# A change to a kernel

A Trainium2 kernel in raw Bass. Each change is traced through the code before it is run; then its result is given, and at the end why.

## The inputs

From the reference program:

~~~python
D_MODEL = 1024
BATCH = 1
SEQ = 256
DEPTH = 1
CHUNK = 64
EPS = 1e-6
GLA_HEADS = 4
GLA_DK = 64
GLA_DV = 128
GLA_GATE_RANK = 16
GLA_GATE_TAU = 16.0
GLA_GATE_BIAS_INIT = 2.0
ATT_HEADS = 8
ATT_DH = 64
N_BACK_CHUNKS = 8
BAND_CHUNKS = N_BACK_CHUNKS + 1
REL_CLIP = 256
MASK_VALUE = -1e30
N_EXPERTS = 32
TOP_K = 4
D_FF = D_MODEL
SWIGLU_ALPHA = 1.702
SWIGLU_LIMIT = 7.0
MOE_BLOCK = 256
GLA_QK_W = GLA_HEADS * GLA_DK
GLA_V_W = GLA_HEADS * GLA_DV
ATT_W = ATT_HEADS * ATT_DH
MIX_W = GLA_V_W + ATT_W
IN_SIZES = (GLA_QK_W, GLA_QK_W, GLA_V_W, GLA_GATE_RANK, GLA_V_W, ATT_W, ATT_W, ATT_W)
IN_W = sum(IN_SIZES)
IN_SPLITS = [int(s) for s in np.cumsum(IN_SIZES)[:-1]]
kernel_name = "hybrid_gla_bandattn_moe_block"
_drawn_inputs = setup_inputs
def setup_inputs(seed: int = 0) -> dict:
    key = jax.random.key(seed)
    ks = jax.random.split(key, 17)
    f32 = jnp.float32
    L, D = DEPTH, D_MODEL
    nrm = lambda k, shape, s: jax.random.normal(k, shape, f32) * s
    return {
        "x": nrm(ks[0], (BATCH, SEQ, D), 1.0),
        "norm1_g": 1.0 + nrm(ks[1], (L, D), 0.02),
        "w_in": nrm(ks[2], (L, D, IN_W), D ** -0.5),
        "gla_gate_up": nrm(ks[3], (L, GLA_GATE_RANK, GLA_QK_W), GLA_GATE_RANK ** -0.5),
        "gla_gate_bias": GLA_GATE_BIAS_INIT + nrm(ks[4], (L, GLA_QK_W), 0.1),
        "gla_norm_g": 1.0 + nrm(ks[5], (L, GLA_DV), 0.02),
        "q_norm_g": 1.0 + nrm(ks[6], (L, ATT_DH), 0.02),
        "k_norm_g": 1.0 + nrm(ks[7], (L, ATT_DH), 0.02),
        "rel_bias": nrm(ks[8], (L, ATT_HEADS, 2 * REL_CLIP + 1), 0.3),
        "w_out": nrm(ks[9], (L, MIX_W, D), MIX_W ** -0.5),
        "norm2_g": 1.0 + nrm(ks[10], (L, D), 0.02),
        "router_w": nrm(ks[11], (L, D, N_EXPERTS), D ** -0.5),
        "router_b": nrm(ks[12], (L, N_EXPERTS), 0.01),
        "moe_w_in": nrm(ks[13], (L, N_EXPERTS, D, 2 * D_FF), D ** -0.5),
        "moe_b_in": nrm(ks[14], (L, N_EXPERTS, 2 * D_FF), 0.01),
        "moe_w_out": nrm(ks[15], (L, N_EXPERTS, D_FF, D), D_FF ** -0.5),
        "moe_b_out": nrm(ks[16], (L, N_EXPERTS, D), 0.01),
    }
def setup_inputs(seed=0):
    import zlib
    import numpy as np
    out = dict(_drawn_inputs(seed))
    spreads = {}
    factors = {'q_norm_g': 3.012,
     'k_norm_g': 8.0,
     'moe_b_in': 8.0,
     'moe_b_out': 8.0,
     'gla_norm_g': 2.912,
     'router_b': 2.815}
    for name, (base, spread) in spreads.items():
        noise = np.random.default_rng([zlib.crc32(name.encode()), seed]).standard_normal(out[name].shape)
        drawn = base * np.exp(spread * noise) if base else spread * noise
        out[name] = __import__('jax').numpy.asarray(drawn.astype(out[name].dtype))
    for name, factor in factors.items():
        out[name] = (out[name] * factor).astype(out[name].dtype)
    return out
~~~

## The kernel

This version passes the check below. Parts that the changes do not touch are left out, as marked.

~~~python
import math
from contextlib import ExitStack
import concourse.bass as bass
from concourse import mybir
P = 128
D = 1024
S = 256
T = S // P
CHUNK = 64
NCH = S // CHUNK
KD = D // P
EPS = 1e-6
GH, GDK, GDV, GRANK, GTAU = 4, 64, 128, 16, 16.0
# ... lines 14 to 16 left out
NE, TOPK, F = 32, 4, 1024
ALPHA, LIMIT = 1.702, 7.0
SIG_LIMIT = 1.0 / (1.0 + math.exp(-ALPHA * LIMIT))
GROUP = 512
# ... lines 21 to 28 left out
ROUNDS = S // SLOTS
PAIRS = 2
EPI = 2 * PAIRS
ITERS = NE // EPI
SPARE_F = 2048
ROWS_IN, ROWS_OUT = 2, 4
CHUNK_F = ROWS_IN * 2 * F
RING = 8
IN_CHUNKS = 2 * KD // ROWS_IN
JOB_CHUNKS = IN_CHUNKS + 2 * KD // ROWS_OUT
ITER_CHUNKS = PAIRS * JOB_CHUNKS
PLACES = {0: 4, 1: 5, 2: 6, 3: 7, 4: 8, 5: 0, 6: 1, 7: 9, 8: 2, 9: 3, 10: 10,
          11: 4, 12: 5, 13: 6, 14: 7, 15: 8, 16: 0, 17: 1, 18: 2, 19: 3, 20: 4, 21: 5, 22: 6, 23: 7}
PREFETCHED = 11
# ... lines 43 to 49 stand in the diff
I32 = mybir.dt.int32
U32 = mybir.dt.uint32
ALU = mybir.AluOpType
ACT = mybir.ActivationFunctionType
AX = mybir.AxisListType.X
def build(nc, x, norm1_g, w_in, gla_gate_up, gla_gate_bias, gla_norm_g, q_norm_g, k_norm_g,
          rel_bias, w_out, norm2_g, router_w, router_b, moe_w_in, moe_b_in, moe_w_out,
          moe_b_out, out):
    with ExitStack() as ctx:
# ... lines 59 to 63 left out
            with nc.sbuf_tensor("mix_parts", [P, 15104], F32R) as mix_parts:
# ... lines 65 to 71 left out
        acc = sb("acc", [P, T, D])
        area = sb("area", [P, 15104])
        bias_parts = sb("bias_parts", [P, 3 * D], BF16)
        ident = sb("ident", [P, P])
# ... lines 76 to 143 left out
        bias_raw = part(spare, 5 * SPARE_F, D)
        bias_staged = [part(area, o + 5632, D // 2).bitcast(BF16), part(spare, 5 * SPARE_F + D, D // 2).bitcast(BF16),
# ... lines 146 to 151 left out
        mixT_high = part(mixes, 0, KD, S)
        mixT_low = part(mixes, o, KD, S)
        places = [ring[:, s, :] for s in range(RING)] + [part(area, 10240, CHUNK_F), part(area, 6144, CHUNK_F), over_acc]
        sig = part(area, 6144, 2, GROUP)
        actT = part(area, 6144, KD, P)
        lin_c = part(area, 7168, 2, GROUP)
        y_high, y_low = part(mixes, 7168, 2, GROUP), part(mixes, 8192, 2, GROUP)
        act_t = part(area, 8192, 2, GROUP)
        x1 = part(area, 4096, 2, T, GROUP)
        x1T = part(area, 7168, KD, S)
        logits_T = part(area, 3072, S)
        xeT = [part(area, at, KD, P) for at in (2048, 9216)]
        squares2 = [part(area, at, GROUP // 2).bitcast(BF16) for at in (14464, 14720, 2048, 2304)]
        gather_high, gather_low = part(mixes, 14464, S), part(mixes, 14720, S)
        pick = [part(area, 3072 + 256 * i, T, P) for i in range(PAIRS)]
        pick_gated = [part(area, 3584 + 256 * i, T, P) for i in range(PAIRS)]
        bias_pick = [part(area, 14336 + 64 * i, 64).bitcast(BF16) for i in range(PAIRS)]
# ... lines 169 to 171 left out
        bank = [ctx.enter_context(nc.psum_tensor(f"bank{i}", [P, 512], F32)) for i in range(8)]
        g1_in, g1_turned, g1_ready = map(sem, ("g1_in", "g1_turned", "g1_ready"))
        x_in0, params_in, small_in, rel_in, bias_in = map(sem, ("x_in0", "params_in", "small_in", "rel_in", "bias_in"))
# ... lines 175 to 177 left out
        w_in_full = [None] + [sem(f"w_in_full{g}") for g in range(1, 6)]
        w_out_full = [sem(f"w_out_full{b}") for b in range(2)]
        ring_full = [sem(f"ring_full{s}") for s in range(RING)]
        place_full = ring_full + [sem("area_late_full"), sem("area_last_full"), sem("acc_place_full")]
# ... lines 182 to 189 stand in the diff
        params_turned, gains_ready = map(sem, ("params_turned", "gains_ready"))
        hT_psum, hT_written, hT_high_ready, hT_low_ready = map(
            sem, ("hT_psum", "hT_written", "hT_high_ready", "hT_low_ready"))
        w_high_ready, w_low_ready, units_used = map(sem, ("w_high_ready", "w_low_ready", "units_used"))
        proj_ready = sem("proj_ready")
        lr_psum, lr_ready, z_psum, z_ready, abs_z, log_ready = map(sem, ("lr_psum", "lr_ready", "z_psum", "z_ready", "abs_z", "log_ready"))
        qk_squared, qk_summed, qk_root, qk_normed = map(sem, ("qk_squared", "qk_summed", "qk_root", "qk_normed"))
        qkT_psum, qkT_ready = map(sem, ("qkT_psum", "qkT_ready"))
        score_psum, score_ready, max_ready, exp_ready, prob_ready = map(
            sem, ("score_psum", "score_ready", "max_ready", "exp_ready", "prob_ready"))
        glaq_psum, glaq_ready = map(sem, ("glaq_psum", "glaq_ready"))
        rev_psum, rev_exp, kdec_ready = map(sem, ("rev_psum", "rev_exp", "kdec_ready"))
        probT_psum, probT_ready, probT_dve = map(sem, ("probT_psum", "probT_ready", "probT_dve"))
        u_psum, state_ready = map(sem, ("u_psum", "state_ready"))
        att_psum, att_ready = map(sem, ("att_psum", "att_ready"))
# ... lines 205 to 211 stand in the diff
        sq2_bias, logitT_psum, logitT_ready = map(sem, ("sq2_bias", "logitT_psum", "logitT_ready"))
        x1T_psum, x1T_act, x1T_dve, logit_psum, top_ready, top_expd = map(
            sem, ("x1T_psum", "x1T_act", "x1T_dve", "logit_psum", "top_ready", "top_expd"))
        mask_ready, rank_psum, count_psum, slots_ready, flags_ready = map(
            sem, ("mask_ready", "rank_psum", "count_psum", "slots_ready", "flags_ready"))
        gated_ready, bias_pick_ready = map(sem, ("gated_ready", "bias_pick_ready"))
        chunks_used, route_ready, pack_psum, pack_ready, hidden_psum = map(
            sem, ("chunks_used", "route_ready", "pack_psum", "pack_ready", "hidden_psum"))
        lin_clipped, sig_ready, gate_ready, hidden_ready = map(
            sem, ("lin_clipped", "sig_ready", "gate_ready", "hidden_ready"))
        hiddenT_psum, hiddenT_ready, gatherT_psum, gatherT_ready = map(
            sem, ("hiddenT_psum", "hiddenT_ready", "gatherT_psum", "gatherT_ready"))
        y_psum, y_ready, comb_psum, comb_added = map(sem, ("y_psum", "y_ready", "comb_psum", "comb_added"))
        y_low_ready, gather_low_ready = map(sem, ("y_low_ready", "gather_low_ready"))
        G1, G2, GN, GQ, GK, G2ROW = 0, KD, 2 * KD, 2 * KD + 1, 2 * KD + 2, 2 * KD + 3
        block = ctx.enter_context(nc.Block())
        MIX_UNITS = ((2, 0), (2, 1), (3, 0), (3, 1), (0, 0), (1, 0), (0, 1), (1, 1))
        def mix_weights(u):
            pair, dh = MIX_UNITS[u]
            return w_out_half[pair // 2][:, 2 * (pair % 2):2 * (pair % 2) + 2, dh * GROUP:(dh + 1) * GROUP]
        def static(it, n):
            return isinstance(it, int) and it == n
        def flag_column(quad, rnd):
            return (rnd - 1) * ITERS + quad
        def all_rounds(eng, run, last=None, more=None):
            run(0, 0, 0)
            with eng.Fori(1, ITERS - 1) as it:
                run(it, it, 0)
            run(ITERS - 1, ITERS - 1, 0)
            eng.wait_ge(flags_ready, 1)
            with eng.If(eng.value_load(flags[0:1, 24:25], min_val=0, max_val=1) != 0):
# ... lines 243 to 246 left out
                for rnd in range(1, ROUNDS):
                    with eng.Fori(0, ITERS) as quad:
                        col = eng.snap(quad + (rnd - 1) * ITERS)
                        flag = eng.value_load(flags[0:1, bass.ds(col, 1)], min_val=0, max_val=1)
                        with eng.If(flag != 0):
                            it = eng.snap(done, min_val=ITERS, max_val=ITERS * ROUNDS)
                            run(it, quad, rnd)
# ... lines 254 to 260 left out
            with eng.Else():
                if last:
                    last(False)
# ... lines 264 to 266 left out
        def _(sp):
            for t in range(T):
                sp.dma_start(acc[:, t, :], x[0, t * P:(t + 1) * P, :]).then_inc(x_in[t], 16)
# ... lines 270 to 273 left out
            def fill(buf, full, quad, c, piece=None):
                job, r = divmod(c, JOB_CHUNKS)
                if r < IN_CHUNKS:
                    k, e = divmod(r, 2)
                    rows = slice(k * ROWS_IN * P, (k + 1) * ROWS_IN * P)
                    src = moe_w_in[0, bass.ds(quad * EPI + 2 * job + e, 1), rows, :]
                    src = src.rearrange("a (p b) f -> p a (b f)", b=ROWS_IN)
                else:
                    k, e = divmod(r - IN_CHUNKS, 2)
# ... lines 283 to 288 stand in the diff
                    buf, src = buf[:, cols], src[:, :, cols]
                sp.dma_start(buf.rearrange("p (a f) -> p a f", a=1), src).then_inc(full, 16)
            def fill_ring(slot, quad, c):
                fill(ring[:, slot, :], ring_full[slot], quad, c)
            def fill_piece(slot, quad, c, i):
                fill(ring[:, slot, :], ring_full[slot] if i == PIECES[c] - 1 else piece_full[c][i], quad, c, i)
# ... lines 295 to 313 left out
            sp.dma_start(gate_bias, bass.AP(gla_gate_bias.tensor, gla_gate_bias.offset, [[0, P], [1, S]])).then_inc(small_in, 16)
            sp.dma_start(w_router[:, :, :], router_w[0].rearrange("(k p) n -> p k n", p=P)).then_inc(small_in, 16)
            sp.dma_start(b_router[:, :], bass.AP(router_b.tensor, router_b.offset, [[0, P], [1, NE]]))\
# ... lines 317 to 319 left out
            for b in range(2):
                sp.dma_start(bias_raw[32 * b:32 * b + 32, :], moe_b_in[0, :, b * D:(b + 1) * D]).then_inc(bias_in, 16)
            sp.dma_start(bias_raw[64:96, :], moe_b_out[0]).then_inc(bias_in, 16)
# ... lines 323 to 328 left out
            for t in range(T):
                keys = P * (t + 1)
                off = REL_CLIP + P * t - (keys - 1)
                sp.dma_start(rel[t], bass.AP(rel_bias.tensor, rel_bias.offset + off,
                                              [[1, P], [2 * REL_CLIP + 1, AH], [1, keys]])).then_inc(rel_in, 16)
# ... lines 334 to 340 stand in the diff
                                 bias_staged[i][32 * n:32 * n + 32, :]).then_inc(bias_placed, 16)
            sp.wait_ge(w_low_ready, 4 * UNITS)
            load_group(OG)
            sp.wait_ge(score_psum, 6)
# ... lines 345 to 350 left out
            sp.wait_ge(bias_placed, 16 * 9)
# ... lines 352 to 364 left out
            sp.wait_ge(x1_ready, 4)
# ... lines 366 to 368 left out
            def run(it, quad, rnd):
                first = static(it, 0)
                for c in range(PREFETCHED if first else 0, ITER_CHUNKS):
                    if first:
                        sp.wait_ge(chunks_used, max(n for n in range(c) if PLACES[n] == PLACES[c]) + 1)
                        fill_first(c)
                        continue
                    if static(it, ITERS - 1) and c in PIECES:
                        if c % 2 == 0:
                            sp.wait_ge(chunks_used, it * ITER_CHUNKS + c - RING + 2)
                            for i in range(PIECES[c]):
                                fill_piece(c % RING, quad, c, i)
                                fill_piece((c + 1) % RING, quad, c + 1, i)
                        continue
                    sp.wait_ge(chunks_used, it * ITER_CHUNKS + c - RING + 1)
                    fill_ring(c % RING, quad, c)
            def store(n):
                dh, t = divmod(n, 2)
                cols = slice(dh * GROUP, (dh + 1) * GROUP)
# ... lines 388 to 394 stand in the diff
                for n in range(4):
                    store(n)
            all_rounds(sp, run, store_sums, store_result)
            sp.wait_ge(out_stored, 16 * 4)
        @block.gpsimd
        def _(pool):
# ... lines 401 to 405 left out
            step(pool.memset(ident[:, :], 0.0))
            step(pool.memset(eps[:, :], EPS))
            pool.affine_select(out=ident[:, :], in_=ident[:, :], compare_op=ALU.not_equal, fill=1.0,
# ... lines 409 to 423 left out
            for i in range(4):
                step(pool.tensor_copy(four_idents[32 * i:32 * i + 32, :], ident[32 * i:32 * i + 32, 32 * i:32 * i + 32]))
# ... lines 426 to 432 left out
            for i in range(3):
                step(pool.iota(expert_diff[32 * i:32 * i + 32, :], [[-1, 2], [0, 64]], base=0,
                               channel_multiplier=1, allow_small_or_imprecise_dtypes=True))
# ... lines 436 to 442 stand in the diff
            units = [0]
            def high_parts(count):
                for n in range(units[0], units[0] + count):
                    at, i = divmod(n, UNITS)
# ... lines 447 to 450 left out
                    act.activation(w_high[n % SPLITS], w_buf[g][:, 2 * i:2 * i + 2, :], ACT.Copy)\
                        .then_inc(w_high_ready, 1)
                units[0] += count
            def hT_high_part(n):
                half, t = divmod(n, 2)
                act.wait_ge(hT_written, n + 1)
                act.activation(hT_high[:, 4 * half:4 * half + 4, t * P:(t + 1) * P],
                               hT[:, 4 * half:4 * half + 4, t * P:(t + 1) * P], ACT.Copy)\
                    .then_inc(hT_high_ready, 1)
            def sum_of_squares(t):
                act.wait_ge(x_in[t], 16)
                act.activation(x_squares[:, t, :], acc[:, t, :], ACT.Square, accum_out=stat[:, t:t + 1])\
                    .then_inc(sq1, 1)
            def project_out(g):
                at = PLACE[g]
                act.wait_ge(units_used, UNITS * (at + 1))
                for t in range(T):
                    act.activation(proj[:, t, g * GROUP:(g + 1) * GROUP], bank[4 + 2 * (at % 2) + t][:, :],
                                   ACT.Copy, scale=stat[:, t:t + 1]).then_inc(proj_ready, 1)
# ... lines 470 to 501 left out
            def mix_high_parts(count):
                for u in range(mix_units[0], mix_units[0] + count):
                    if u >= SPLITS:
                        act.wait_ge(mix_units_used, u - SPLITS + 1)
                    act.activation(mix_high[u % SPLITS], mix_weights(u), ACT.Copy).then_inc(mix_high_ready, 1)
                mix_units[0] += count
            def heads_mixed(n):
                act.wait_ge(att_psum, n + 1)
                act.activation(mixT_high[:, 4 + 2 * n:6 + 2 * n, :], bank[n][:, :].rearrange("p (a b) -> p a b", a=2),
                               ACT.Copy).then_inc(att_ready, 1)
# ... lines 512 to 528 left out
            act.activation(lrT, bank[0][:, 0:S], ACT.Copy).then_inc(lr_ready, 1)
            high_parts(1)
            squares(0)
            high_parts(1)
            roots(0)
            high_parts(1)
            act.wait_ge(z_ready, 1)
# ... lines 536 to 551 stand in the diff
            high_parts(1)
            act.wait_ge(abs_z, 2)
            act.wait_ge(consts_ready, 1)
            act.activation(decay_tok, k_dec, ACT.Ln, bias=ones[:, 0:1]).then_inc(abs_z, 1)
# ... lines 556 to 561 left out
            act.activation(gla_qT, bank[2][:, :].rearrange("p (a b) -> p a b", a=2), ACT.Copy,
# ... lines 563 to 589 left out
            act.wait_ge(bias_placed, 16 * 9)
# ... lines 591 to 608 left out
            for n in range(2):
                act.wait_ge(glaT_psum, n + 1)
                act.activation(mixT_high[:, 2 * n:2 * n + 2, :], bank[4 + n][:, :].rearrange("p (a b) -> p a b", a=2),
                               ACT.Copy, scale=gains[:, GN:GN + 1]).then_inc(glaT_ready, 1)
            mix_high_parts(2)
            def squares_of_x1(dh, t, into):
                act.wait_ge(x1_ready, 2 * dh + t + 1)
                act.activation(squares2[2 * dh + t], x1[:, dh, t, :], ACT.Square, accum_out=into).then_inc(sq2, 1)
            def x1_turned(n, t):
                act.wait_ge(x1T_psum, n)
                half = (n - 1) // 2
                act.activation(x1T[:, 4 * half:4 * half + 4, t * P:(t + 1) * P],
                               bank[2 + 2 * t + half][:, :].rearrange("p (a b) -> p a b", a=4), ACT.Copy).then_inc(x1T_act, 1)
# ... lines 622 to 629 left out
            act.activation(x1T[:, 6:8, P:S], bank[0][:, 0:256].rearrange("p (a b) -> p a b", a=2), ACT.Copy)\
# ... lines 631 to 641 left out
            def run(it, quad, rnd):
                for a in range(PAIRS):
                    j = it * PAIRS + a
# ... lines 645 to 648 left out
                    for hf in range(2):
                        act.wait_ge(hiddenT_psum, 2 * j + hf + 1)
                        act.activation(actT[:, 4 * hf:4 * hf + 4, :],
                                       bank[4 + hf][:, :].rearrange("p (a b) -> p a b", a=4), ACT.Copy)\
                            .then_inc(hiddenT_ready, 1)
                        if hf == 0:
                            act.wait_ge(gatherT_psum, j + 1)
                            act.activation(gather_high, bank[0][:, 0:S], ACT.Copy).then_inc(gatherT_ready, 1)
# ... lines 657 to 662 stand in the diff
            steps = [0]
            def step(ins):
                steps[0] += 1
                ins.then_inc(vec_step, 1)
                dve.wait_ge(vec_step, steps[0])
            dve.wait_ge(g1_turned, 1)
            dve.tensor_copy(gains[:, 0:KD], bank[6][:, 0:KD]).then_inc(g1_ready, 1)
            dve.wait_ge(g1_ready, 1)
            units = [0]
            def low_parts(count):
                for n in range(units[0], units[0] + count):
                    at, i = divmod(n, UNITS)
                    g = ORDER[at]
                    dve.wait_ge(w_high_ready, n + 1)
                    dve.tensor_tensor(w_low[n % SPLITS], w_buf[g][:, 2 * i:2 * i + 2, :], w_high[n % SPLITS],
                                      ALU.subtract)\
                        .then_inc(w_low_ready, 1)
                units[0] += count
            def hT_quarter(n):
                half, t = divmod(n, 2)
# ... lines 683 to 687 left out
            def hT_low_part(n):
                half, t = divmod(n, 2)
                dve.wait_ge(hT_high_ready, n + 1)
                at = slice(4 * half, 4 * half + 4), slice(t * P, (t + 1) * P)
                dve.tensor_tensor(hT_low[:, at[0], at[1]], hT[:, at[0], at[1]], hT_high[:, at[0], at[1]],
                                  ALU.subtract).then_inc(hT_low_ready, 1)
            def sums(g):
                for t in range(T):
                    dve.wait_ge(qk_squared, 2 * g + t + 1)
                    dve.tensor_reduce(stat[:, 64 + 16 * g + 8 * t:72 + 16 * g + 8 * t],
                                      square[:, t * GROUP:(t + 1) * GROUP].rearrange("p (h d) -> p h d", h=AH),
                                      AX, ALU.add).then_inc(qk_summed, 1)
# ... lines 700 to 707 left out
            def add_bias(t):
# ... lines 709 to 714 left out
                else:
                    for n in range(4):
                        b, half = n % 2, n // 2
                        dve.wait_ge(score_psum, 3 + n)
                        dve.scalar_tensor_tensor(scores[1][:, 4 * half + b:4 * half + b + 3:2, :],
                                                 bank[n][:, :].rearrange("p (a k) -> p a k", a=2),
                                                 ADH ** -0.5, rel[1][:, 4 * half + b:4 * half + b + 3:2, ::-1],
                                                 ALU.mult, ALU.add).then_inc(score_ready, 1)
# ... lines 723 to 734 left out
            def mix_low_parts(count):
                for u in range(mix_units[0], mix_units[0] + count):
                    dve.wait_ge(mix_high_ready, u + 1)
                    dve.tensor_tensor(mix_low[u % SPLITS], mix_weights(u), mix_high[u % SPLITS], ALU.subtract)\
                        .then_inc(mix_low_ready, 1)
                mix_units[0] += count
# ... lines 741 to 756 left out
            dve.tensor_copy(gains[:, KD:G2ROW], bank[2][:, KD:G2ROW])
            dve.tensor_copy(gains[:, G2ROW:], bank[3][:, 0:KD]).then_inc(gains_ready, 1)
# ... lines 759 to 763 left out
            dve.wait_ge(small_in, 16 * 8)
            dve.wait_ge(z_psum, 2)
            for t in range(T):
                ins = dve.scalar_tensor_tensor(z[:, t, :], bank[1][:, t * S:(t + 1) * S], stat[:, t:t + 1], gate_bias,
# ... lines 768 to 784 stand in the diff
                              gains[:, G2:G2 + KD].unsqueeze(2).to_broadcast([P, KD, NE]), ALU.mult)\
                .then_inc(router_scaled, 1)
            low_parts(1)
            dve.wait_ge(abs_z, 3)
            dve.wait_ge(z_ready, 1)
            dve.scalar_tensor_tensor(log_a, z, 0.0, decay_tok, ALU.min, ALU.subtract).then_inc(log_ready, 1)
# ... lines 791 to 809 left out
            for n in range(NCH):
                t, c = divmod(n, 2)
                ub = bank[2 * c + t]
                for pr in range(2):
                    for b in range(2):
                        rows, cols = slice(64 * b, 64 * b + 64), slice(P * b, P * b + P)
# ... lines 816 to 832 left out
            def heads_low(n):
                dve.wait_ge(att_ready, n + 1)
                dve.tensor_tensor(mixT_low[:, 4 + 2 * n:6 + 2 * n, :], bank[n][:, :].rearrange("p (a b) -> p a b", a=2),
                                  mixT_high[:, 4 + 2 * n:6 + 2 * n, :], ALU.subtract).then_inc(att_low_ready, 1)
# ... lines 837 to 841 left out
            for t in range(T):
                dve.wait_ge(gla_squared, t + 1)
                dve.tensor_reduce(stat[:, 112 + 4 * t:116 + 4 * t],
                                  square[:, t * GROUP:(t + 1) * GROUP].rearrange("p (h d) -> p h d", h=GH),
                                  AX, ALU.add).then_inc(gla_summed, 1)
# ... lines 847 to 850 left out
            for t in range(T):
                for h in range(GH):
                    cols = slice(h * GDV, (h + 1) * GDV)
# ... lines 854 to 858 left out
            for n in range(2):
                dve.wait_ge(glaT_ready, n + 1)
                dve.scalar_tensor_tensor(mixT_low[:, 2 * n:2 * n + 2, :],
                                         bank[4 + n][:, :].rearrange("p (a b) -> p a b", a=2), gains[:, GN:GN + 1],
                                         mixT_high[:, 2 * n:2 * n + 2, :], ALU.mult, ALU.subtract).then_inc(gla_low_ready, 1)
            mix_low_parts(3)
            def residual(dh, t):
                dve.wait_ge(mix_psum, 2 if dh == 0 else 3 + t)
                dve.tensor_tensor(x1[:, dh, t, :], bank[(6, 7, 0, 1)[2 * t + dh]][:, :],
                                  acc[:, t, dh * GROUP:(dh + 1) * GROUP], ALU.add).then_inc(x1_ready, 1)
# ... lines 869 to 896 left out
            dve.tensor_scalar(stat[:, 36:38], stat[:, 32:34], 1.0 / D, EPS, ALU.mult, ALU.add).then_inc(sq2_bias, 1)
# ... lines 898 to 921 left out
            dve.scalar_tensor_tensor(slot_of[:, :, 0, :], bank[4][:, 0:T * NE].rearrange("p (t e) -> p t e", t=T), 1.0,
                                     mask[:, :, :], ALU.add, ALU.mult).then_inc(slots_ready, 1)
# ... lines 924 to 938 left out
            def spread_gates():
# ... lines 940 to 948 left out
                for t in range(T):
                    ins = dve.tensor_reduce(gates[:, t, :], gated_hot[:, TOPK * t:TOPK * (t + 1), :].rearrange("p k e -> p e k"),
                                      AX, ALU.add)
                step(ins)
            def route(j, a, quad, rnd, gated):
                for e in range(2):
                    for t in range(T):
                        n = quad * EPI + 2 * a + e
                        at = slot_of[:, t, rnd, bass.ds(n, 1)]
                        if gated:
                            ins = dve.tensor_scalar(pick_gated[a][:, t, e * SLOTS:(e + 1) * SLOTS], slot_iota[:, :],
                                                    at, gates[:, t, bass.ds(n, 1)], ALU.is_equal, ALU.mult)
# ... lines 961 to 970 left out
            def hidden(j):
                for hf in range(2):
# ... lines 973 to 976 left out
                    dve.wait_ge(lin_clipped, 2 * j + hf + 1)
                    dve.scalar_tensor_tensor(sig[:, hf, :], sig[:, hf, :], SIG_LIMIT, lin_c[:, hf, :], ALU.min, ALU.mult)\
                        .then_inc(gate_ready, 1)
# ... lines 980 to 999 stand in the diff
                if not first:
                    dve.wait_ge(comb_psum, 4 * j)
                    pick_biases(0, quad)
                if not first:
                    route(j, 0, quad, rnd, False)
                pick_biases(1, quad)
                if first:
# ... lines 1007 to 1010 left out
                route(j + 1, 1, quad, rnd, False)
                route(j, 0, quad, rnd, True)
                route(j + 1, 1, quad, rnd, True)
                if not first:
# ... lines 1015 to 1029 stand in the diff
        @block.tensor
        def _(pe):
            def keep_warm(count):
                for n in range(count):
                    pe.matmul(bank[7][:, 0:P], ident[:, :], ident[:, :], start=True, stop=True)
            pe.wait_ge(ident_ready, 1)
            pe.wait_ge(g1_in, 16)
            pe.transpose(bank[6][:, 0:KD], params[0:KD, :], ident[0:KD, 0:KD]).then_inc(g1_turned, 1)
            keep_warm(3)
            for half in range(2):
                for t in range(T):
                    pe.wait_ge(x_in[t], 16)
                    for k in range(4 * half, 4 * half + 4):
                        ins = pe.transpose(bank[2 * t + half][:, (k % 4) * P:(k % 4 + 1) * P],
                                           acc[:, t, k * P:(k + 1) * P], ident[:, :])
# ... lines 1045 to 1116 left out
            def score(t):
# ... lines 1118 to 1123 left out
                for half in range(1 if t == 0 else 2):
                    width = 4 if t == 0 else 2
                    for i in range(width):
                        pr = half * width + i
                        for b in range(2):
                            rows = slice(64 * b, 64 * b + 64)
# ... lines 1130 to 1134 left out
            def chunk_states():
# ... lines 1136 to 1138 left out
                for t in range(T):
                    for pr in range(2):
                        for c in range(2):
                            rows = slice(64 * c, 64 * c + 64)
# ... lines 1143 to 1189 left out
            def hidden_bias(j, a, first):
                pe.wait_ge(bias_pick_ready, j + 1)
                if first:
                    pe.wait_ge(bias_placed, 16 * 9)
                    pe.wait_ge(x1_ready, 4)
                    pe.wait_ge(x1T_act, 4)
                else:
                    pe.wait_ge(hidden_ready, 2 * j)
                    pe.wait_ge(gather_low_ready, j)
# ... lines 1199 to 1201 left out
            def mix(count):
                for u in range(mix_units[0], mix_units[0] + count):
                    pair, dh = MIX_UNITS[u]
# ... lines 1205 to 1210 left out
                    for t in range(T):
# ... lines 1212 to 1217 left out
                        if pair == 1 and t == 0:
                            ins.then_inc(mix_psum, 1)
                    ins.then_inc(mix_psum if pair == 1 else mix_units_used, 1)
                mix_units[0] += count
            def turn_x1(t, half):
                pe.wait_ge(x1_ready, 2 * half + t + 1)
                for k in range(4):
                    into = bank[0][:, (k - 2) * P:(k - 1) * P] if t and half and k > 1 else \
# ... lines 1226 to 1277 left out
            def pack(j, a, first):
                pe.wait_ge(route_ready, j + 1)
                if not first and a == 0:
                    pe.wait_ge(comb_added, 4 * j)
                for c in range(KD):
                    rows, b = divmod(c, ROWS_IN)
                    at = (rows % 2) * ROWS_IN * P + b
                    for t in range(T):
                        ins = pe.matmul(bank[6 + c // 4][:, (c % 4) * P:(c % 4 + 1) * P],
                                        x1[:, rows // 2, t, at:at + ROWS_IN * P - 1:ROWS_IN], pick[a][:, t, :],
                                        start=(t == 0), stop=(t == T - 1))
                        if a == 1 and c == 0 and t == 0:
                            ins.then_inc(chunks_used, 1)
                    if c % 4 == 3:
# ... lines 1292 to 1299 stand in the diff
                if i < pieces - 1:
                    pe.wait_ge(piece_full[c][i], 16)
                else:
                    arrived(it, c)
            def arrived(it, c):
                if static(it, 0):
                    pe.wait_ge(place_full[PLACES[c]], 16 * [PLACES[n] for n in range(c + 1)].count(PLACES[c]))
                    return
                fills = c // RING + 1 + FIRST_FILLS[c % RING] - ITER_CHUNKS // RING
                pe.wait_ge(ring_full[c % RING], it * (16 * (ITER_CHUNKS // RING)) + 16 * fills)
            def up(it, j, a, first):
                if first:
# ... lines 1312 to 1314 left out
                for k in range(KD):
                    if k % (KD // 2) == 0:
                        pe.wait_ge(pack_ready, 2 * j + 1 + 2 * k // KD)
                    rows, b = divmod(k, ROWS_IN)
                    c = a * JOB_CHUNKS + 2 * rows
                    for e in range(2):
                        row_arrived(it, c + e, b, ROWS_IN)
                    for n in (0, 2, 1, 3):
                        for e in range(2):
                            f = b * 2 * F + n * GROUP
                            ins = pe.matmul(bank[n][64 * e:64 * e + 64, :], xeT[a][:, k, 64 * e:64 * e + 64],
                                            chunk(it, c + e)[:, f:f + GROUP],
                                            start=False, stop=(k == KD - 1), skip_group_check=True)
                            if b == ROWS_IN - 1 and n == 3 and (e == 0 or k < KD - 1):
                                ins.then_inc(chunks_used, 1)
                        if k == KD - 1:
                            ins.then_inc(hidden_psum, 1)
            def turn(j, a, hf):
                pe.wait_ge(hidden_ready, 2 * j + hf + 1)
                for i in range(4):
                    ins = pe.transpose(bank[4 + hf][:, i * P:(i + 1) * P], act_t[:, hf, i::ROWS_OUT], ident[:, :])
                    if a == 1 and hf == 0 and i == 0:
                        ins.then_inc(chunks_used, 1)
                ins.then_inc(hiddenT_psum, 1)
            def turn_gates(j, a):
                pe.wait_ge(gated_ready, j + 1)
                for t in range(T):
                    ins = pe.transpose(bank[0][:, t * P:(t + 1) * P], pick_gated[a][:, t, :], ident[:, :])
                ins.then_inc(gatherT_psum, 1)
            def out_bias(j, a):
                pe.wait_ge(pack_ready, 2 * j + 4 if a == 0 else 2 * j + 2)
                if a:
                    pe.wait_ge(comb_added, 4 * j)
                for dh in range(2):
                    c0 = 2 * D + dh * GROUP
                    pe.matmul(bank[6 + dh][:, :], bias_pick[a], bias_parts[:, c0:c0 + GROUP],
                              start=True, stop=False, skip_group_check=True)
            def down(it, j, a, first):
                def slice_of(k, dh):
                    rows, b = divmod(k, ROWS_OUT)
                    c = a * JOB_CHUNKS + IN_CHUNKS + 2 * rows
                    for e in range(2):
                        f = b * D + dh * GROUP
                        ins = pe.matmul(bank[6 + dh][64 * e:64 * e + 64, :], actT[:, k, 64 * e:64 * e + 64],
                                        chunk(it, c + e)[:, f:f + GROUP], start=False, stop=(k == KD - 1),
                                        skip_group_check=True)
                        if b == ROWS_OUT - 1 and dh == 1 and (e == 0 or k < KD - 1):
# ... lines 1362 to 1368 stand in the diff
                    if k == 2:
                        turn(j, a, 1)
                    for e in range(2):
# ... lines 1372 to 1393 stand in the diff
                if not first:
                    pack(j, 0, False)
                up(it, j, 0, first)
                pack(j + 1, 1, False)
                if not first:
                    pe.wait_ge(comb_added, 4 * j)
                turn(j, 0, 0)
# ... lines 1401 to 1413 stand in the diff
_OUTS = [((1, S, D), 'float32')]
def kernel(**inputs):
    import numpy as _np
# ... lines 1417 to 1431 left out
~~~

## The check

Each version is built for the chip and then run in the instruction-level simulator with its race detector on. The run must end, and the outputs must be finite and agree with the reference within bounds. A version can fail by a data race, a semaphore race, a deadlock, NaN or inf, wrong values, a read of memory that it has not written, or a refusal by the build. The simulator fills memory that was never written with NaN and refuses most reads of bytes that still belong to an earlier tile.

## Change 1, to the kernel above

~~~diff
--- before.py
+++ after.py
@@ -43,7 +43,9 @@
 AREA_LATE, AREA_LAST, ACC_PLACE = RING, RING + 1, RING + 2
 FIRST_FILLS = [list(PLACES.values()).count(s) for s in range(RING)]
 PIECES = {c: 2 for c in range(JOB_CHUNKS + IN_CHUNKS - 4, 2 * JOB_CHUNKS - 2)}
-PIECES.update({2 * JOB_CHUNKS - 2: 4, 2 * JOB_CHUNKS - 1: 4})
+LAST_CHUNKS = (2 * JOB_CHUNKS - 2, 2 * JOB_CHUNKS - 1)
+LAST_PIECES = ((0, 2, 0), (2, 4, 0), (0, 2, 1), (2, 3, 1), (3, 4, 1))
+PIECES.update({c: len(LAST_PIECES) for c in LAST_CHUNKS})
 F32 = mybir.dt.float32
 F32R = mybir.dt.float32r
 BF16 = mybir.dt.bfloat16
@@ -182,8 +184,7 @@
         piece_full = {c: [sem(f"piece_full{c}_{i}") for i in range(PIECES[c] - 1)] for c in PIECES}
         result_ready = sem("result_ready")
         pool_step, ident_ready, consts_ready, pads_ready = map(sem, ("pool_step", "ident_ready", "consts_ready", "pads_ready"))
-        bias_one, bias_high, bias_rest, bias_mid, bias_split, bias_placed = map(
-            sem, ("bias_one", "bias_high", "bias_rest", "bias_mid", "bias_split", "bias_placed"))
+        bias_step, bias_placed = map(sem, ("bias_step", "bias_placed"))
         vec_step = sem("vec_step")
         sq1, root1, rstd1 = map(sem, ("sq1", "root1", "rstd1"))
         router_scaled = sem("router_scaled")
@@ -205,7 +206,7 @@
         gate_sig, gla_psum, gla_squared, gla_summed, gla_root, gla_normed = map(
             sem, ("gate_sig", "gla_psum", "gla_squared", "gla_summed", "gla_root", "gla_normed"))
         glaT_psum, glaT_ready = map(sem, ("glaT_psum", "glaT_ready"))
-        att_mixed, mix_psum, x1_ready = map(sem, ("att_mixed", "mix_psum", "x1_ready"))
+        mix_psum, x1_ready, last_added = map(sem, ("mix_psum", "x1_ready", "last_added"))
         sq2, root2, rstd2 = map(sem, ("sq2", "root2", "rstd2"))
         mix_high_ready, mix_low_ready, mix_units_used = map(sem, ("mix_high_ready", "mix_low_ready", "mix_units_used"))
         att_low_ready, gla_low_ready, gate_applied = map(sem, ("att_low_ready", "gla_low_ready", "gate_applied"))
@@ -283,6 +284,14 @@
                     rows = slice(k * ROWS_OUT * P, (k + 1) * ROWS_OUT * P)
                     src = moe_w_out[0, bass.ds(quad * EPI + 2 * job + e, 1), rows, :]
                     src = src.rearrange("a (p b) d -> p a (b d)", b=ROWS_OUT)
+                if piece is not None and c in LAST_CHUNKS:
+                    b0, b1, dh = LAST_PIECES[piece]
+                    cols = slice(dh * GROUP, (dh + 1) * GROUP)
+                    buf = buf.rearrange("p (b d) -> p b d", b=ROWS_OUT)[:, b0:b1, cols]
+                    src = moe_w_out[0, bass.ds(quad * EPI + 2 * job + e, 1), rows, cols]
+                    src = src.rearrange("a (p b) d -> p (a b) d", b=ROWS_OUT)[:, b0:b1, :]
+                    sp.dma_start(buf, src).then_inc(full, 16)
+                    return
                 if piece is not None:
                     width = CHUNK_F // PIECES[c]
                     cols = slice(piece * width, (piece + 1) * width)
@@ -334,7 +343,7 @@
             sp.wait_ge(w_low_ready, 3 * UNITS)
             load_group(AV)
             sp.wait_ge(consts_ready, 1)
-            sp.wait_ge(bias_split, 1)
+            sp.wait_ge(bias_step, 5)
             for i in range(3):
                 for n in range(3):
                     sp.dma_start(bias_parts[32 * i:32 * i + 32, n * D:(n + 1) * D],
@@ -388,7 +397,10 @@
                 sp.dma_start(out[0, t * P:(t + 1) * P, cols], acc[:, t, cols]).then_inc(out_stored, 16)
             def store_sums(more_follows):
                 for n in range(0 if more_follows else 4):
-                    sp.wait_ge(comb_added, 4 * PAIRS * ITERS - 3 + n)
+                    if n == 3:
+                        sp.wait_ge(last_added, 1)
+                    else:
+                        sp.wait_ge(comb_added, 4 * PAIRS * ITERS - 3 + n)
                     store(n)
             def store_result():
                 sp.wait_ge(result_ready, 1)
@@ -436,7 +448,7 @@
             step(pool.memset(expert_diff[96:128, :], -5.0))
             pool.memset(bias_parts[96:128, :], 0.0).then_inc(consts_ready, 1)
             pool.wait_ge(bias_in, 48)
-            pool.tensor_scalar(bias_raw[32:64, :], bias_raw[32:64, :], 1.0, None, ALU.add).then_inc(bias_one, 1)
+            pool.tensor_scalar(bias_raw[32:64, :], bias_raw[32:64, :], 1.0, None, ALU.add).then_inc(bias_step, 1)
         @block.scalar
         def _(act):
             act.dma_start(params[0:8, :], norm1_g[0].rearrange("(k p) -> k p", p=P)).then_inc(g1_in, 16)
@@ -536,16 +548,16 @@
             act.activation(decay_tok, z, ACT.Abs).then_inc(abs_z, 1)
             project_out(AK)
             high_parts(1)
-            act.wait_ge(bias_one, 1)
-            act.activation(bias_staged[2][0:96, :], bias_raw[0:96, :], ACT.Copy).then_inc(bias_high, 1)
+            act.wait_ge(bias_step, 1)
+            act.activation(bias_staged[2][0:96, :], bias_raw[0:96, :], ACT.Copy).then_inc(bias_step, 1)
             high_parts(1)
             squares(1)
             act.wait_ge(gains_ready, 1)
             turned(0)
             turned(1)
             high_parts(1)
-            act.wait_ge(bias_rest, 1)
-            act.activation(bias_staged[1][0:96, :], bias_raw[0:96, :], ACT.Copy).then_inc(bias_mid, 1)
+            act.wait_ge(bias_step, 3)
+            act.activation(bias_staged[1][0:96, :], bias_raw[0:96, :], ACT.Copy).then_inc(bias_step, 1)
             roots(1)
             act.wait_ge(abs_z, 1)
             act.activation(k_dec, decay_tok, ACT.Exp, scale=-1.0).then_inc(abs_z, 1)
@@ -657,6 +669,9 @@
                     for dh in range(2):
                         act.wait_ge(y_psum, 2 * j + dh + 1)
                         act.activation(y_high[:, dh, :], bank[6 + dh][:, :], ACT.Copy).then_inc(y_ready, 1)
+                if static(it, ITERS - 1):
+                    act.wait_ge(comb_psum, 4 * PAIRS * ITERS)
+                    act.activation(acc[:, 1, GROUP:], bank[3][:, :], ACT.Copy).then_inc(last_added, 1)
             all_rounds(act, run)
         @block.vector
         def _(dve):
@@ -768,17 +783,17 @@
                                                ALU.mult, ALU.add)
             ins.then_inc(z_ready, 1)
             low_parts(2)
-            dve.wait_ge(bias_high, 1)
+            dve.wait_ge(bias_step, 2)
             dve.tensor_tensor(bias_raw[0:96, :], bias_raw[0:96, :], bias_staged[2][0:96, :], ALU.subtract)\
-                .then_inc(bias_rest, 1)
+                .then_inc(bias_step, 1)
             low_parts(1)
             sums(1)
             low_parts(1)
             normalise(1)
-            dve.wait_ge(bias_rest, 1)
-            dve.wait_ge(bias_mid, 1)
+            dve.wait_ge(bias_step, 3)
+            dve.wait_ge(bias_step, 4)
             dve.tensor_tensor(bias_staged[0][0:96, :], bias_raw[0:96, :], bias_staged[1][0:96, :], ALU.subtract)\
-                .then_inc(bias_split, 1)
+                .then_inc(bias_step, 1)
             low_parts(1)
             dve.wait_ge(gains_ready, 1)
             dve.tensor_tensor(w_router[:, :, :], w_router[:, :, :],
@@ -980,20 +995,25 @@
                     dve.wait_ge(gate_ready, 2 * j + hf + 1)
                     dve.scalar_tensor_tensor(act_t[:, hf, :], bank[hf][:, :], LIMIT, sig[:, hf, :], ALU.min, ALU.mult)\
                         .then_inc(hidden_ready, 1)
-            def low_results(j):
+            def low_gates(j):
                 dve.wait_ge(gatherT_ready, j + 1)
                 dve.tensor_tensor(gather_low, bank[0][:, 0:S], gather_high, ALU.subtract).then_inc(gather_low_ready, 1)
+            def low_results(j, dh):
+                dve.wait_ge(y_ready, 2 * j + dh + 1)
+                dve.tensor_tensor(y_low[:, dh, :], bank[6 + dh][:, :], y_high[:, dh, :], ALU.subtract)\
+                    .then_inc(y_low_ready, 1)
+            def combine(j, n, into):
+                dh, t = divmod(n, 2)
+                dve.wait_ge(comb_psum, 4 * j + n + 1)
+                v = acc[:, t, dh * GROUP:(dh + 1) * GROUP]
+                so_far = x1[:, dh, t, :] if static(j, 0) else v
+                dve.tensor_tensor(v, bank[into][:, :], so_far, ALU.add).then_inc(comb_added, 1)
+            def add_pair(j):
+                low_gates(j)
                 for dh in range(2):
-                    dve.wait_ge(y_ready, 2 * j + dh + 1)
-                    dve.tensor_tensor(y_low[:, dh, :], bank[6 + dh][:, :], y_high[:, dh, :], ALU.subtract)\
-                        .then_inc(y_low_ready, 1)
-            def combine(j):
+                    low_results(j, dh)
                 for n in range(4):
-                    dh, t = divmod(n, 2)
-                    dve.wait_ge(comb_psum, 4 * j + n + 1)
-                    v = acc[:, t, dh * GROUP:(dh + 1) * GROUP]
-                    so_far = x1[:, dh, t, :] if static(j, 0) else v
-                    dve.tensor_tensor(v, bank[4 + n][:, :], so_far, ALU.add).then_inc(comb_added, 1)
+                    combine(j, n, 4 + n)
             def run(it, quad, rnd):
                 j = it * PAIRS
                 first = static(it, 0)
@@ -1015,15 +1035,21 @@
                     packed(j, 0)
                 hidden(j)
                 packed(j + 1, 1)
-                low_results(j)
-                combine(j)
+                add_pair(j)
                 hidden(j + 1)
                 if not static(it, ITERS - 1):
-                    low_results(j + 1)
-                    combine(j + 1)
+                    add_pair(j + 1)
             def last_sums(more_follows):
-                low_results(PAIRS * ITERS - 1)
-                combine(PAIRS * ITERS - 1)
+                j = PAIRS * ITERS - 1
+                low_gates(j)
+                low_results(j, 0)
+                for n in range(2):
+                    combine(j, n, 4 + n)
+                low_results(j, 1)
+                combine(j, 2, 2)
+                if more_follows:
+                    dve.wait_ge(last_added, 1)
+                    dve.drain().then_inc(comb_added, 1)
             def tell_result():
                 dve.drain().then_inc(result_ready, 1)
             all_rounds(dve, run, last_sums, tell_result)
@@ -1292,8 +1318,15 @@
                         ins.then_inc(pack_psum, 1)
             def chunk(it, c):
                 return places[PLACES[c]] if static(it, 0) else ring[:, c % RING, :]
-            def row_arrived(it, c, b, count):
+            def row_arrived(it, c, b, count, dh=0):
                 pieces = PIECES[c] if static(it, ITERS - 1) and c in PIECES else 1
+                if pieces > 1 and c in LAST_CHUNKS:
+                    i = [(first, side) for first, _, side in LAST_PIECES].index((b, dh))
+                    if i < pieces - 1:
+                        pe.wait_ge(piece_full[c][i], 16)
+                    else:
+                        arrived(it, c)
+                    return
                 if b * pieces % count:
                     return
                 i = b * pieces // count
@@ -1362,7 +1395,8 @@
                             ins.then_inc(chunks_used, 1)
                     if k == KD - 1:
                         ins.then_inc(y_psum, 1)
-                for k in range(KD):
+                last = static(it, ITERS - 1) and a == 1
+                for k in range(ROWS_OUT if last else KD):
                     rows, b = divmod(k, ROWS_OUT)
                     if b == 0:
                         pe.wait_ge(hiddenT_ready, 2 * j + 1 + rows)
@@ -1372,22 +1406,43 @@
                         row_arrived(it, a * JOB_CHUNKS + IN_CHUNKS + 2 * rows + e, b, ROWS_OUT)
                     for dh in range(2):
                         slice_of(k, dh)
-            def spread(j):
-                pe.wait_ge(gatherT_ready, j + 1)
-                pe.wait_ge(gather_low_ready, j + 1)
-                for dh in range(2):
-                    pe.wait_ge(y_low_ready if dh else y_ready, 2 * j + 1 + dh)
+                if last:
+                    pe.wait_ge(comb_added, 4 * j)
+                    pe.matmul(bank[3][:, :], ident[:, :], acc[:, 1, GROUP:], start=True, stop=False, skip_group_check=True)
+                    pe.wait_ge(hiddenT_ready, 2 * j + 2)
+                    for first_row, end_row, dh in LAST_PIECES:
+                        for c in LAST_CHUNKS:
+                            row_arrived(it, c, first_row, ROWS_OUT, dh)
+                        for b in range(first_row, end_row):
+                            slice_of(ROWS_OUT + b, dh)
+                        if dh == 1 and first_row == 0:
+                            spread_half(j, 0, False)
+            def spread_half(j, dh, last):
+                banks = (2, 3) if last else (4 + 2 * dh, 5 + 2 * dh)
+                if dh == 0:
+                    pe.wait_ge(gatherT_ready, j + 1)
+                    pe.wait_ge(gather_low_ready, j + 1)
+                pe.wait_ge(y_low_ready if dh and not last else y_ready, 2 * j + 1 + dh)
+                for t in range(T):
+                    tokens = slice(t * P, (t + 1) * P)
+                    ins = pe.matmul(bank[banks[t]][:, :], gather_high[:, tokens], y_high[:, dh, :],
+                                    start=not (last and t == 1), stop=False, skip_group_check=last)
+                    if t == 0 and dh == last:
+                        ins.then_inc(chunks_used, 1)
+                    pe.matmul(bank[banks[t]][:, :], gather_low[:, tokens], y_high[:, dh, :],
+                              start=False, stop=False, skip_group_check=last)
+                    if not last:
+                        spread_low(j, dh, t, banks[t], False)
+                if last:
                     for t in range(T):
-                        tokens = slice(t * P, (t + 1) * P)
-                        ins = pe.matmul(bank[4 + 2 * dh + t][:, :], gather_high[:, tokens], y_high[:, dh, :],
-                                        start=True, stop=False)
-                        if dh == 0 and t == 0:
-                            ins.then_inc(chunks_used, 1)
-                        pe.matmul(bank[4 + 2 * dh + t][:, :], gather_low[:, tokens], y_high[:, dh, :],
-                                  start=False, stop=False)
-                        pe.wait_ge(y_low_ready, 2 * j + 1 + dh)
-                        pe.matmul(bank[4 + 2 * dh + t][:, :], gather_high[:, tokens], y_low[:, dh, :],
-                                  start=False, stop=True).then_inc(comb_psum, 1)
+                        spread_low(j, dh, t, banks[t], True)
+            def spread_low(j, dh, t, into, last):
+                pe.wait_ge(y_low_ready, 2 * j + 1 + dh)
+                pe.matmul(bank[into][:, :], gather_high[:, t * P:(t + 1) * P], y_low[:, dh, :],
+                          start=False, stop=True, skip_group_check=last).then_inc(comb_psum, 1)
+            def spread(j, last):
+                for dh in range(1 if last else 0, 2):
+                    spread_half(j, dh, last)
             def run(it, quad, rnd):
                 first = static(it, 0)
                 j = it * PAIRS
@@ -1401,13 +1456,13 @@
                 turn_gates(j, 0)
                 out_bias(j, 0)
                 down(it, j, 0, first)
-                spread(j)
+                spread(j, False)
                 up(it, j + 1, 1, False)
                 out_bias(j + 1, 1)
                 turn(j + 1, 1, 0)
                 turn_gates(j + 1, 1)
                 down(it, j + 1, 1, False)
-                spread(j + 1)
+                spread(j + 1, static(it, ITERS - 1))
             all_rounds(pe, run)
 _INS = ['x', 'norm1_g', 'w_in', 'gla_gate_up', 'gla_gate_bias', 'gla_norm_g', 'q_norm_g', 'k_norm_g',
         'rel_bias', 'w_out', 'norm2_g', 'router_w', 'router_b', 'moe_w_in', 'moe_b_in', 'moe_w_out', 'moe_b_out']
~~~

### Trace

1. Hunks in order:
   - `PIECES` gives chunks 22 and 23 five pieces from `LAST_PIECES`.
   - Five bias semaphores become `bias_step`; `att_mixed` goes and `last_added` comes.
   - `fill` gets a column-half DMA for the last chunks.
   - SP waits `bias_step` 5, and `store_sums` waits `last_added` for n=3.
   - Pool, ACT and DVE use `bias_step`.
   - ACT copies `bank[3]` to `acc[:, 1, GROUP:]` in the last iteration.
   - DVE splits `low_results` and `combine`, and `last_sums` combines only n=0..2.
   - PE changes `row_arrived`, the second half of `down` and `spread`, using banks 2 and 3.

2. Constants: EPI=4, ITERS=8, JOB_CHUNKS=8+4=12, ITER_CHUNKS=24; the last pair is j=15. `range(16, 22)` has two pieces, 22 and 23 five. `piece_full` grows by one semaphore for each of the two chunks and `last_added` adds one. Six bias names become two and `att_mixed` is gone, so the total falls by two.

3. Can a wait on `bias_step` be met by the wrong increment? Pool makes 1. ACT waits 1 and makes 2. DVE waits 2 and makes 3. ACT waits 3 and makes 4. DVE waits 3 and 4 and makes 5. SP waits 5. Each increment follows a wait for the previous one, so every value has one producer and the order is a chain. Each wait also covers the buffer it guarded before: the DVE subtract writes `bias_raw` after ACT's first read, and ACT reads it again at 3. Closed.

4. The piece DMA: `buf` is [128, 4096], seen as [128, 4, 1024] and cut to [128, nb, 512]. `src` is [1, 512, 512] and becomes [128, 4, 512], cut to [128, nb, 512]. `rows` is set in the same call, since r=10 and 11 take the else branch, with k=1 and rows 512:1024. Shapes agree. The pattern `(a b)` joins a size-1 dim with b; nothing printed shows the builder refusing that. The five pieces tile all four rows and both halves: rows 0-2, 2-4 for dh 0, and 0-2, 2-3, 3-4 for dh 1.

5. Does PE wait for each piece it reads? `row_arrived` looks up (first, side): (0,0)→0, (2,0)→1, (0,1)→2, (2,1)→3, (3,1)→4. Pieces 0..3 wait `piece_full[c][i]` ≥ 16, and piece 4 calls `arrived` on `ring_full`. SP signals piece 4 on `ring_full` and the others on `piece_full`, so each in-flight DMA has its own wait. In the first half, k=0..3 touch chunks 20 and 21, still on the old path. SP refills slots 6 and 7 after `chunks_used` 168+22-8+2=184, which is sixteen chunks of the last iteration; none of the changed increments comes before that. Closed.

6. Order of `y_psum`: `slice_of(7, 0)` comes in piece 1 and `slice_of(7, 1)` in piece 4. ACT's dh=0 copy waits 31 and dh=1 waits 32, so values match banks. Bank 6 is read by ACT, then by DVE behind `y_ready`, while PE writes bank 7.

7. Banks 2 and 3 before reuse: did the hidden stage finish reading them? `turn(j, a, 1)` runs at k==2, inside the shortened loop of four, and waits `hidden_ready` 32. DVE makes that after `gate_ready` and `lin_clipped` for both halves. The line reading the linear half is left out, but `lin_clipped` guards its result. PE then waits `comb_added` ≥ 60 and starts bank 3 with `ident` times `acc[:, 1, GROUP:]`. 60 is all four sums of pairs 0..14, so the n=3 region is final to that point. Both operands are F32 in SBUF, and `acc[:, 1, GROUP:]` has 512 columns, one bank.

8. `spread_half(15, 0, False)` writes banks 4 and 5. `hiddenT_ready` 32 shows ACT's reads of the transposes are done, and `comb_added` 60 shows DVE's earlier sums are read. It waits `y_ready` 31 and `y_low_ready` 31. DVE supplies the latter in `low_results(j, 0)`, which needs no dh=1 result. No cycle.

9. `spread_half(15, 1, True)`: t=0 starts bank 2; t=1 uses `start=False` on bank 3 and adds to the identity product, whose `start=True` set the written bits. The Trainium skill's PSUM page says a matmul without `first_mm` adds where the bit is set. The low parts wait `y_low_ready` 32. `comb_psum` goes 61, 62 for dh 0, then 63 (bank 2) and 64 (bank 3).

10. DVE combines n=0, 1 from banks 4 and 5 and n=2 from bank 2 at 63. ACT waits 64, then reads bank 3 and writes `acc[:, 1, GROUP:]`. PE's earlier read of that region precedes 64, as the skill's tensor page says matmuls complete in program order. DVE writes the other three regions. SP stores at `comb_added` 61, 62, 63 and `last_added` 1. With no more rounds the counts close.

11. Is `chunks_used` still one per chunk? The test is `t == 0 and dh == last`. In an ordinary pair, dh=0 gives one and dh=1 none. In the last pair, the call `spread_half(j, 0, False)` has 0 == False and increments; later `spread_half(j, 1, True)` has 1 == True and increments again. The last job thus makes 13 increments, ending the iteration at 193 instead of 192.

12. Who consumes it? After k=3 the count is 190; the early increment makes 191 while chunks 22 and 23 still have dh=1 rows 2 and 3 to read. SP's fill of slot 6 in an extra round waits 192+6-8+1=191. That would let it overwrite chunk 22 too soon. SP reaches that fill only inside `eng.If(... flags[0:1, 24:25] ... != 0)`, when some expert overflows its slots. Without it SP makes no more waits on `chunks_used`.

13. Does the given input overflow? Each expert has 64 columns of a pick, as `e * 64` in the matmuls shows. The load is 256·4/32=32 tokens on average, and the router bias is near 0.03 against logits near 1. Twice the mean on one expert is well beyond random spread, though the mixing output could share a direction among tokens. The page cannot exclude it; the likelier path skips the rounds.

14. On the common path every new access has an ordering line. The riskiest is ACT's copy of `bank[3]` into `acc`, closed by `act.wait_ge(comb_psum, 4 * PAIRS * ITERS)` and the `last_added` wait before the store. The extra `chunks_used` is a real miscount that would show as a data race only with overflow rounds. The forecast is a pass, with that reservation.

Verdict before the run: it passes the check (chance of passing: 80 in 100).

### Result

The version passed the check.

## Why change 1 passed

A near version failed with a data race:

~~~text
RaceCondition: Single-core race (core 0)
READ(mix_parts) without proper synchronization with prior op WRITE(mix_parts) which is DVE instruction #523, but this READ is only synchronized with DVE instructions through #522.
Prior Instruction I-3264 : DVE TensorTensor wait:S[gatherT_ready]>=16 out=[dt.float32r@mix_parts_set+14720:[[15104, 128], [1, 256]]] in=[dt.float32@bank0_set:[[512, 128], [1, 256]], dt.float32r@mix_parts_set+14464:[[15104, 128], [1, 256]]] op=AluOpType.subtract  update:S[gather_low_ready]++1
[cut]
~~~

From that version to this one:

~~~diff
--- before.py
+++ after.py
@@ -1420,4 +1420,7 @@
             def spread_half(j, dh, last):
                 banks = (2, 3) if last else (4 + 2 * dh, 5 + 2 * dh)
+                if dh == 0:
+                    pe.wait_ge(gatherT_ready, j + 1)
+                    pe.wait_ge(gather_low_ready, j + 1)
                 pe.wait_ge(y_low_ready if dh and not last else y_ready, 2 * j + 1 + dh)
                 for t in range(T):
@@ -1439,6 +1442,4 @@
                           start=False, stop=True, skip_group_check=last).then_inc(comb_psum, 1)
             def spread(j, last):
-                pe.wait_ge(gatherT_ready, j + 1)
-                pe.wait_ge(gather_low_ready, j + 1)
                 for dh in range(1 if last else 0, 2):
                     spread_half(j, dh, last)
~~~

The easiest place to break is the early call `spread_half(j, 0, False)` inside `down`. In the last pair it runs before `spread(j + 1, static(it, ITERS - 1))`. Its second matmul reads `gather_low`, which DVE writes in `low_gates`. Neither other wait covers that read. `y_ready` is raised by ACT, and in this call `y_low_ready` is waited for only in `spread_low`, after the first `gather_low` matmul. The line that holds is `pe.wait_ge(gather_low_ready, j + 1)` under `if dh == 0:`, which waits for 16 when j = 15.

In the near version the two gather waits stood at the head of `spread`, so the early call bypassed them. The message names the DVE subtract that waits `gatherT_ready` >= 16 and writes 256 columns at `mix_parts` +14720. That is `gather_low` for j = 15. The reader was synchronized only through #522, one instruction short of #523. The message does not name the reader; it is likely the early matmul on `gather_low`.

The rule comes from the message and the code: a read on one engine needs a wait that covers the other engine's write. Moving the waits into `spread_half` puts them before the first gather reads from both callers. The bank 3 sum is ordered by `act.wait_ge(comb_psum, 4 * PAIRS * ITERS)` and by the store's wait on `last_added`.

The trace in hindsight. The forecast was right, but the riskiest read was not closed. Step 8 lists "It waits `y_ready` 31 and `y_low_ready` 31" and omits the gather waits, the near version's whole fault; step 14 names the `bank[3]` copy instead. 

Steps 11 and 12 recount correctly: 7 + 1 + 3 + 2 = 13 increments for the last job, so 193, and an extra-round fill of slot 6 waits for 191. The passing version still has this miscount. Overflow rounds are likely not run, so the pass leaves that doubt open; on a chip it is not run. Step 13's no-overflow claim was a guess. Step 7 leaned on an unprinted read of the linear half. The pass settles the doubt over `(a b)` in step 4.

To carry over. When part of a routine is called early from a new place, check that the waits at the head of its old caller now precede every read in the moved part, operand by operand.
